# A change to a kernel

A Trainium2 kernel in Tile for eight cores. Each change is traced through the code before it is run; then its result is given, and at the end why.

## The inputs

From the reference program:

~~~python
D_MODEL = 1024
BATCH = 1
SEQ = 256
DEPTH = 1
SSM_EXPAND = 2
D_INNER = SSM_EXPAND * D_MODEL
SSM_HEAD_DIM = 64
SSM_HEADS = D_INNER // SSM_HEAD_DIM
SSM_GROUPS = 4
SSM_STATE = 128
SSM_CONV = 4
SSM_CHUNK = 128
D_CONV = D_INNER + 2 * SSM_GROUPS * SSM_STATE
ATT_HEADS = 16
ATT_HEAD_DIM = 64
ATT_KV_GROUPS = 4
ATT_HPG = ATT_HEADS // ATT_KV_GROUPS
ATT_WIDTH = ATT_HEADS * ATT_HEAD_DIM
KV_WIDTH = ATT_KV_GROUPS * ATT_HEAD_DIM
CMP_BLOCK = 32
CMP_STRIDE = 16
CMP_HIDDEN = 256
SLC_BLOCK = 64
SLC_TOPK = 16
WINDOW = 512
ATT_Q_BLOCK = 64
FORCE_BONUS = 1000.0
N_BRANCH = 2
EPS = 1e-6
NEG_INF = -1e30
IN_SIZES = (D_INNER, D_CONV, SSM_HEADS, ATT_WIDTH, 6 * KV_WIDTH, 3 * ATT_HEADS, ATT_WIDTH, N_BRANCH * D_MODEL)
IN_SPLITS = tuple(int(v) for v in np.cumsum(IN_SIZES)[:-1])
IN_TOTAL = int(sum(IN_SIZES))
kernel_name = 'hybrid_ssd_nsa_griffin_block'
_drawn_inputs = setup_float32
def setup_float32(seed: int = 0) -> dict:
    key = jax.random.key(0)
    ks = jax.random.split(key, 24)
    nl = DEPTH
    def nrm(k, shape, sd):
        return jax.random.normal(k, shape, jnp.float32) * sd
    dt0 = jnp.exp(jax.random.uniform(ks[9], (nl, SSM_HEADS), jnp.float32, math.log(1e-3), math.log(1e-1)))
    fan_cmp = CMP_BLOCK * ATT_HEAD_DIM
    return {
        'x': nrm(ks[0], (BATCH, SEQ, D_MODEL), 1.0),
        'c': nrm(ks[1], (BATCH, D_MODEL), 1.0),
        'w_ada': nrm(ks[2], (nl, D_MODEL, 3 * D_MODEL), 0.5 * D_MODEL ** -0.5),
        'b_ada': nrm(ks[3], (nl, 3 * D_MODEL), 0.01),
        'g_pre': 1.0 + nrm(ks[4], (nl, D_MODEL), 0.05),
        'g_post': 1.0 + nrm(ks[5], (nl, D_MODEL), 0.05),
        'w_in': nrm(ks[6], (nl, D_MODEL, IN_TOTAL), D_MODEL ** -0.5),
        'conv_w': nrm(ks[7], (nl, SSM_CONV, D_CONV), SSM_CONV ** -0.5),
        'conv_b': nrm(ks[8], (nl, D_CONV), 0.01),
        'dt_bias': dt0 + jnp.log(-jnp.expm1(-dt0)),
        'a_log': jnp.log(jax.random.uniform(ks[10], (nl, SSM_HEADS), jnp.float32, 1.0, 16.0)),
        'd_skip': 1.0 + nrm(ks[11], (nl, SSM_HEADS), 0.1),
        'g_ssm_norm': 1.0 + nrm(ks[12], (nl, D_INNER), 0.05),
        'w_ssm_out': nrm(ks[13], (nl, D_INNER, D_MODEL), D_INNER ** -0.5),
        'cmp_pos_k': nrm(ks[14], (nl, CMP_BLOCK, ATT_HEAD_DIM), 0.1),
        'cmp_w1_k': nrm(ks[15], (nl, fan_cmp, CMP_HIDDEN), fan_cmp ** -0.5),
        'cmp_w2_k': nrm(ks[16], (nl, CMP_HIDDEN, ATT_HEAD_DIM), CMP_HIDDEN ** -0.5),
        'cmp_pos_v': nrm(ks[17], (nl, CMP_BLOCK, ATT_HEAD_DIM), 0.1),
        'cmp_w1_v': nrm(ks[18], (nl, fan_cmp, CMP_HIDDEN), fan_cmp ** -0.5),
        'cmp_w2_v': nrm(ks[19], (nl, CMP_HIDDEN, ATT_HEAD_DIM), CMP_HIDDEN ** -0.5),
        'w_nsa_out': nrm(ks[20], (nl, ATT_WIDTH, D_MODEL), ATT_WIDTH ** -0.5),
        'w_out': nrm(ks[21], (nl, D_MODEL, D_MODEL), D_MODEL ** -0.5),
    }
def setup_float32(seed=0):
    import zlib
    import numpy as np
    out = dict(_drawn_inputs(seed))
    spreads = {}
    factors = {'b_ada': 4.38,
     'conv_b': 8.0,
     'd_skip': 2.923,
     'g_ssm_norm': 2.891,
     'cmp_pos_k': 64.0,
     'cmp_pos_v': 6.157,
     'cmp_w1_k': 5.192,
     'cmp_w2_k': 5.071}
    for name, (base, spread) in spreads.items():
        noise = np.random.default_rng([zlib.crc32(name.encode()), seed]).standard_normal(out[name].shape)
        drawn = base * np.exp(spread * noise) if base else spread * noise
        out[name] = jnp.asarray(drawn.astype(out[name].dtype))
    for name, factor in factors.items():
        out[name] = (out[name] * factor).astype(out[name].dtype)
    return out
def setup_inputs():
    return {k: jnp.asarray(v).astype(jnp.bfloat16) for k, v in setup_float32(0).items()}
~~~

## The kernel

This version passes the check below. Parts that the changes do not touch are left out, as marked.

~~~python
from contextlib import ExitStack
import ml_dtypes
import numpy as np
import concourse.bass as bass
from concourse import mybir
BF = mybir.dt.bfloat16
F32 = mybir.dt.float32
ACT = mybir.ActivationFunctionType
ALU = mybir.AluOpType
AX = mybir.AxisListType
ALL = ("core_a", "core_b", "hbm")
GROUPS = [list(range(8))]
EPS = 1e-6
def input_shard_spec():
    return {
        "w_ada": (None, None, ALL),
        "b_ada": (None, ALL),
        "dt_bias": (None, ALL),
        "a_log": (None, ALL),
        "d_skip": (None, ALL),
        "g_ssm_norm": (None, ALL),
        "w_ssm_out": (None, ALL, None),
# ... lines 23 to 28 left out
def _bf(a):
    return np.ascontiguousarray(np.asarray(a, np.float32).astype(ml_dtypes.bfloat16))
def _consts():
    i = np.arange(128)
    k, l = i[:, None], i[None, :]
    ident = (k == l).astype(np.float32)
# ... lines 35 to 64 left out
    kaug[:, :512] = np.tile(np.arange(256), 2)
# ... lines 66 to 72 left out
def kernel(tc, ins, outs):
    nc = tc.nc
    V, S, G, P, SY = nc.vector, nc.scalar, nc.gpsimd, nc.tensor, nc.sync
# ... lines 76 to 82 left out
    ET = mybir.EngineType
    order = {ET.PE, ET.Activation, ET.DVE, ET.SP, ET.Pool}
    with ExitStack() as st:
# ... lines 86 to 91 left out
        def T(shape, dt, name):
            return sb.tile(shape, dt, name=name)
        def pp():
            return psp.tile([128, 256], F32, name="pp", tag="pp")
        def big(shape, dt):
            return psb.tile(shape, dt, name="big", tag="big")
        def mm(shape, dt):
            return psm.tile(shape, dt, name="mm", tag="mm")
        ada = T([128, 8, 3], F32, "ada")
        kva = T([64, 8, 272], BF, "kva")
        hg = T([128, 8, 60], BF, "hg")
# ... lines 103 to 111 left out
        sem_of = {t.name: cc.sems[i] for i, t in enumerate(shared)}
        def exchange(out, in_, pattern="R p f -> S p R f", kind="repeat", view=None):
            sem = sem_of[out.name]
            dst = out[:] if view is None else view
            inc = cc.remote_dma_broadcast_einops(dst, in_, remote_sem=sem, **{kind: pattern})
            cc.wait_inc(sem, inc, acquire=[dst])
# ... lines 118 to 121 left out
        pid = SY.partition_id()
        pidg = G.partition_id()
        pidv = V.partition_id()
# ... lines 125 to 134 left out
        ident = T([128, 128], BF, "ident")
        vc8 = T([8, 128], BF, "vc8")
        S.dma_start(out=vc8[:], in_=ins["c"][0].rearrange("(k p) -> k p", p=128))
        S.dma_start(out=ident[:], in_=ident_d[:, :])
        bada = T([1, 384], BF, "bada")
        S.dma_start(out=bada[:], in_=ins["b_ada"][:, :])
        vt_in = T([34, 128], BF, "vt_in")
        S.dma_start(out=vt_in[0:8, :], in_=ins["g_pre"][0].rearrange("(k p) -> k p", p=128))
# ... lines 143 to 151 left out
        G.dma_start(out=vt_in[8:16, :], in_=ins["g_post"][0].rearrange("(k p) -> k p", p=128))
        G.dma_start(out=vt_in[32:34, :], in_=ins["g_ssm_norm"][0].rearrange("(k p) -> k p", p=128))
        pos_in = T([4, 128], BF, "pos_in")
        G.dma_start(out=pos_in[:, 0:64], in_=ins["cmp_pos_k"][0])
        G.dma_start(out=pos_in[:, 64:128], in_=ins["cmp_pos_v"][0])
        win = ins["w_in"][0].rearrange("(k p) n -> p k n", p=128)
# ... lines 158 to 162 left out
        def load(out, in_, ahead=6):
            d = SY.dma_start(out=out, in_=in_)
            if out.free_size() * out.partition_size() < 60000:
                return
            if len(flight) >= ahead:
                tc.add_manual_dep(d.ins, flight[-ahead].ins.name, sync_dep, reason="bounded queue")
            flight.append(d)
        def load_halves(out, in_, ahead=6):
            n = out.shape[1] // 2
            for q in range(2):
                load(out[:, n * q : n * q + n], in_[:, n * q : n * q + n], ahead)
        w_kvc = T([128, 8, 64], BF, "w_kvc")
        kv_off = 6176 + (pid % 2) * 256 + g * 64
        load(w_kvc[:], win[:, :, bass.ds(kv_off, 64)])
        w_t = T([128, 8, 10], BF, "w_t")
        load(w_t[:, :, 0:4], win[:, :, bass.ds(pid * 4 + 5120, 4)])
        dtb = T([128, 4], BF, "dtb")
        load(dtb[:], ins["dt_bias"][0:1, :].broadcast_to([128, 4]))
        alog = T([128, 4], BF, "alog")
        load(alog[:], ins["a_log"][0:1, :].broadcast_to([128, 4]))
        w_kk = T([128, 8, 2, 64], BF, "w_kk")
        w_q = T([128, 8, 128], BF, "w_q")
        load_halves(w_q, win[:, :, bass.ds(pid * 128 + 5152, 128)])
        qaT = T([66, 2, 256], BF, "qaT")
        kaT = T([66, 528], BF, "kaT")
        load(qaT[64:66], qaug_d[bass.ds(pid, 1), :, :, :])
        load(kaT[64:66, :], kaug_d[:, :])
        for b in range(2):
            load(w_kk[:, :, b, :], kvv[:, :, 1 + b, 0, bass.ds(g, 1), :])
        ct = T([128, 930], BF, "ct")
        load(ct[:], ct_d[:, :])
        cb = T([1, 512], BF, "cb")
        load(cb[:, 0:256], ins["conv_b"][:, bass.ds(pid * 256, 256)])
        load(
            cb[:, 256:512].rearrange("o (a n) -> o a n", a=2),
            ins["conv_b"][:, 2048:3072].rearrange("o (a g n) -> o a g n", a=2, g=4)[:, :, bass.ds(g, 1), :],
        )
        w_bc = [T([128, 8, 128], BF, f"w_bc{a}") for a in range(2)]
        for a in range(2):
            for q in range(2):
                load(w_bc[a][:, 4 * q : 4 * q + 4], bcv[:, 4 * q : 4 * q + 4, a, bass.ds(g, 1), :])
        w1 = {}
        w2 = {}
        for n in "kv":
            w1[n] = T([128, 2, 256], BF, "w1" + n)
            load(w1[n][:], ins["cmp_w1_" + n][0].rearrange("(i p) h -> p i h", p=128))
            w2[n] = T([128, 2, 64], BF, "w2" + n)
            load(w2[n][:], ins["cmp_w2_" + n][0].rearrange("(a p) d -> p a d", p=128))
        w_xs = T([128, 8, 256], BF, "w_xs")
        for q in range(2):
            load(w_xs[:, 4 * q : 4 * q + 4], win[:, 4 * q : 4 * q + 4, bass.ds(pid * 256 + 2048, 256)])
        w_vv = T([128, 8, 2, 64], BF, "w_vv")
        w_z = T([128, 8, 256], BF, "w_z")
        load_halves(w_z, win[:, :, bass.ds(pid * 256, 256)])
        for b in range(2):
            load(w_vv[:, :, b, :], kvv[:, :, 1 + b, 1, bass.ds(g, 1), :])
        load(w_t[:, :, 4:10], win[:, :, bass.ds(pid * 6 + 7712, 6)])
        w_za = T([128, 8, 128], BF, "w_za")
        load_halves(w_za, win[:, :, bass.ds(pid * 128 + 7760, 128)])
        w_so = T([128, 2, 1024], BF, "w_so")
        load_halves(w_so, ins["w_ssm_out"][0].rearrange("(j p) n -> p j n", p=128))
        w_mg = [T([128, 8, 128], BF, f"w_mg{a}") for a in range(2)]
        for a in range(2):
            load_halves(w_mg[a], mgv[:, :, a, bass.ds(pid, 1), :])
        w_no = T([128, 8, 128], BF, "w_no")
        load_halves(w_no, ins["w_nsa_out"][0].rearrange("(k p) n -> p k n", p=128))
        et = T([8, 2, 128], BF, "et")
        load(et[:], e_d[:, :, :])
        bst = T([128, 128], F32, "bst")
        load(bst[:], bs_d[:, :])
        xq = T([128, 256], BF, "xq")
        for j in range(4):
            load(
                xq[32 * j : 32 * j + 32, :],
                ins["x"][0][bass.ds(pid * 32, 32), 256 * j : 256 * j + 256],
            )
        T0, SL, NEGM, MCB = ct[:, 0:256], ct[:, 256:384], ct[:, 384:512], ct[:, 512:896]
        ones = ct[:, 128:256]
        qa = [qaT[:, h, :] for h in range(2)]
        ka = [kaT[:, 256 * b : 256 * b + 256] for b in range(2)]
        kca = kaT[:, 512:528]
        wps = psa.tile([128, 256], F32, name="acc", tag="acc")
        def warm(n):
            for _ in range(n):
                P.matmul(wps[:], dum[:, 0:128], dum[:], start=True, stop=True)
        warm(15)
        identf = T([128, 128], F32, "identf")
        G.tensor_copy(identf[:], ident[:])
        onerow = T([1, 256], BF, "onerow")
        V.memset(onerow[:], 1.0)
# ... lines 253 to 259 left out
        junk2 = T([128, 1024], BF, "junk2")
        V.tensor_tensor_reduce(junk2[:], x[:, 0, :], x[:, 0, :], 1.0, 0.0, ALU.mult, ALU.add, accum_out=ssx[:, 0:1])
        S.activation(junk[:], x[:, 1, :], ACT.Square, accum_out=ssx[:, 1:2])
        cps = mm([128, 8], BF)
        P.transpose(cps[:], vc8[:], ident[0:8, 0:8])
        cT = T([128, 8], BF, "cT")
        V.tensor_copy(cT[:], cps[:])
        msx = T([128, 2], F32, "msx")
        V.tensor_scalar(msx[:], ssx[:], 1.0 / 1024, EPS, ALU.mult, ALU.add)
        rsx = T([128, 2], F32, "rsx")
        G.tensor_tensor(rsx[:], msx[:], mhalf[:, 0:2], ALU.pow)
# ... lines 271 to 288 left out
        vt = T([128, 34], F32, "vt")
        V.tensor_copy(vt[:], vps[:])
        diag = T([128, 16, 128], BF, "diag")
        def dg(ti, t):
            return (t * 2 + ti) if ti < 2 else (8 + t * 2 + ti - 2)
        def mkdiag(ti):
            for t in range(4):
                i = dg(ti, t)
                (G if ti < 2 else V).tensor_scalar(diag[:, i, :], ident[:], vt[:, 16 + i : 17 + i], None, ALU.mult)
        for ti in (2, 3, 0, 1):
            mkdiag(ti)
        dsk = T([128, 2], BF, "dsk")
# ... lines 301 to 313 left out
        adaf = ada[:].rearrange("p r f -> p (r f)")
# ... lines 315 to 317 left out
        for k in range(8):
# ... lines 319 to 321 left out
            else:
                S.activation(hT[:, k, :], src, ACT.Identity, bias=adaf[:, k : k + 1], scale=s1[:, k : k + 1])
        def projT(w, ps=None):
            ps = pp() if ps is None else ps
            for k in range(8):
                P.matmul(ps[:], w(k), hT[:, k, :], start=(k == 0), stop=(k == 7))
            return ps
        def small(lo, hi):
            tps = mm([128, 2, 6], F32)
            for c in range(2):
                for k in range(8):
                    P.matmul(tps[:, c, 0 : hi - lo], hT[:, k, 128 * c : 128 * c + 128], w_t[:, k, lo:hi], start=(k == 0), stop=(k == 7))
            return tps[:, :, 0 : hi - lo]
        def conv_in(w, ti, dve=False):
            ps = projT(w)
            if dve:
                V.tensor_copy(uc[ti][:, 3:259], ps[:])
            else:
                S.activation(uc[ti][:, 3:259], ps[:], ACT.Copy)
        def conv(ti):
            ps2 = mm([128, 256], F32)
            for t in range(4):
                P.matmul(ps2[:], diag[:, dg(ti, t), :], uc[ti][:, t : t + 256], start=(t == 0), stop=False)
            P.matmul(ps2[:], cb[:, 128 * ti : 128 * ti + 128], onerow[:], start=False, stop=True)
            th = wk.tile([128, 256], F32, name="th", tag="th")
            S.activation(th[:], ps2[:], ACT.Tanh, scale=0.5)
            o = T([128, 256], BF, f"cv{ti}")
            V.scalar_tensor_tensor(o[:], th[:], 1.0, ps2[:], ALU.add, ALU.mult)
            return o
        def silu2(ps, name):
            th = wk.tile([128, 256], F32, name="th", tag="th")
            S.activation(th[:], ps[:], ACT.Tanh, scale=0.5)
            zs = T([128, 256], BF, name)
            V.scalar_tensor_tensor(zs[:], th[:], 1.0, ps[:], ALU.add, ALU.mult)
            return zs
        pps = mm([64, 8], BF)
        for ni in range(2):
            P.transpose(pps[:, 4 * ni : 4 * ni + 4], pos_in[:, 64 * ni : 64 * ni + 64], ident[0:4, 0:4])
        posT = T([64, 8], F32, "posT")
        kvps = pp()
        for k in range(8):
            P.matmul(kvps[0:64, :], w_kvc[:, k, :], hT[:, k, :], start=(k == 0), stop=(k == 7))
        kvraw = T([64, 256], BF, "kvraw")
        S.activation(kvraw[:], kvps[0:64, :], ACT.Copy)
        exchange(kva, kvraw[:], view=kva[:, :, 0:256])
        dps = small(0, 4)
        dtr = T([128, 2, 4], F32, "dtr")
        V.tensor_tensor(dtr[:], dps, dtb[:].unsqueeze(1).broadcast_to([128, 2, 4]), ALU.add)
        dt = T([128, 2, 4], F32, "dt")
        S.activation(dt[:], dtr[:], ACT.Softplus)
        aexp = T([128, 4], F32, "aexp")
        S.activation(aexp[:], alog[:], ACT.Exp)
        qps = projT(lambda k: w_q[:, k, :])
        V.tensor_scalar(qa[0][0:64, :], qps[0:64, :], 0.125, None, ALU.mult)
        V.tensor_scalar(qa[1][0:64, :], qps[64:128, :], 0.125, None, ALU.mult)
        V.tensor_copy(posT[:], pps[:])
        dth = T([128, 2, 4], F32, "dth")
        V.tensor_scalar(dth[:], dt[:], 0.5, None, ALU.mult)
        adt = T([128, 2, 4], F32, "adt")
        V.scalar_tensor_tensor(adt[:], dt[:], -1.0, aexp[:].unsqueeze(1).broadcast_to([128, 2, 4]), ALU.mult, ALU.mult)
        slm = T([128, 2, 4, 128], BF, "slm")
        tr1 = T([128, 4, 128], BF, "tr1")
        def seg_in(c, hs):
            for h in hs:
                (G if c else V).tensor_scalar(slm[:, c, h, :], SL, adt[:, c, h : h + 1], None, ALU.mult)
                if c == 0:
                    S.activation(tr1[:, h, :], T0[:, 0:128], ACT.Copy, scale=adt[:, 1, h : h + 1])
        dec0 = T([128, 4, 256], BF, "dec0")
        dec1 = T([128, 4, 128], BF, "dec1")
        def seg0(hp):
            sg = big([128, 2, 256], F32)
            for q in range(2):
                h = 2 * hp + q
                P.matmul(sg[:, q, :], slm[:, 0, h, :], T0, start=True, stop=False)
                P.matmul(sg[:, q, 128:256], ones, tr1[:, h, :], start=False, stop=True)
            S.activation(dec0[:, 2 * hp : 2 * hp + 2, :], sg[:], ACT.Exp)
        dskh = T([128, 2], F32, "dskh")
        G.tensor_scalar(dskh[:], dsk[:], 0.5, None, ALU.mult)
        ddiag = T([128, 2, 128], BF, "ddiag")
        for j in range(2):
            G.tensor_scalar(ddiag[:, j, :], ident[:], dskh[:, j : j + 1], None, ALU.mult)
        seg_in(1, range(4))
        kps = projT(lambda k: w_kk[:, k].rearrange("p a d -> p (a d)"))
        S.activation(ka[0][0:64, :], kps[0:64, :], ACT.Copy)
        S.activation(ka[1][0:64, :], kps[64:128, :], ACT.Copy)
        Pm = T([128, 2, 2, 2, 256], BF, "Pm")
        Pc = T([128, 2, 2, 16], BF, "Pc")
        rs = T([128, 2, 2, 3], F32, "rs")
        nmx = T([128, 2, 2, 2], F32, "nmx")
        nmc = T([128, 2, 2], F32, "nmc")
        cf = T([128, 2, 2, 3], F32, "cf")
        def score(h, c):
            n = 128 * (c + 1)
            sp = big([128, 2, 256], F32)
            for b in range(2):
                P.matmul(sp[:, b, 0:n], qa[h][:, 128 * c : 128 * c + 128], ka[b][:, 0:n], start=True, stop=False)
                P.matmul(sp[:, b, n - 128 : n], ident[:], NEGM, start=False, stop=True)
            V.tensor_reduce(nmx[:, c, h, :], sp[:, :, 0:n], AX.X, ALU.max, negate=True)
            for b in range(2):
                S.activation(Pm[:, c, h, b, 0:n], sp[:, b, 0:n], ACT.Exp, bias=nmx[:, c, h, b : b + 1], accum_out=rs[:, c, h, 1 + b : 2 + b])
        def cf_scale(h):
            V.reciprocal(cf[:, :, h, 1:3], rs[:, :, h, 1:3])
            V.scalar_tensor_tensor(cf[:, :, h, 1:3], gsig[:, :, h, 1:3], 1.0, cf[:, :, h, 1:3], ALU.add, ALU.mult)
            for c in range(2):
                for b in range(2):
                    n = 128 * (c + 1)
                    V.tensor_scalar(Pm[:, c, h, b, 0:n], Pm[:, c, h, b, 0:n], cf[:, c, h, 1 + b : 2 + b], None, ALU.mult)
        M0 = T([128, 4, 256], BF, "M0")
        M1 = T([128, 4, 128], BF, "M1")
        def mask0(j):
            V.tensor_tensor(M0[:, 2 * j : 2 * j + 2], dec0[:, 2 * j : 2 * j + 2], cbm[:, 0:256].unsqueeze(1).broadcast_to([128, 2, 256]), ALU.mult)
        def mask1(eng, j):
            eng.tensor_tensor(M1[:, 2 * j : 2 * j + 2], dec1[:, 2 * j : 2 * j + 2], cbm[:, 256:384].unsqueeze(1).broadcast_to([128, 2, 128]), ALU.mult)
        conv_in(lambda k: w_bc[0][:, k, :], 2, dve=True)
        score(0, 0)
        conv_in(lambda k: w_bc[1][:, k, :], 3, dve=True)
        bT = conv(2)
        score(0, 1)
        KK = {n: T([128, 2, 4, 15], BF, "KK" + n) for n in "kv"}
        for ni, n in enumerate("kv"):
            src = kva[:, ni:8:2, bass.ds(pidv * 4, 240)].rearrange("p g (j u) -> p u g j", u=16)
            for q in range(2):
                pos = posT[:, 4 * ni + q : 4 * ni + q + 3 : 2].unsqueeze(2).unsqueeze(3).broadcast_to([64, 2, 4, 15])
                V.tensor_tensor(KK[n][64 * q : 64 * q + 64], src[:, q : q + 3 : 2], pos, ALU.add)
        cT2 = conv(3)
        hps = mm([128, 4, 4, 15], F32)
        for ni, n in enumerate("kv"):
            for a in range(2):
                for i in range(2):
                    P.matmul(hps[:, :, 2 * a + ni, :], w1[n][:, i, 128 * a : 128 * a + 128], KK[n][:, i], start=(i == 0), stop=(i == 1))
        hsb = T([128, 4, 2, 60], BF, "hsb")
        S.activation(hsb[:], hps[:].rearrange("p g a j -> p g (a j)").unsqueeze(2).broadcast_to([128, 4, 2, 60]), ACT.Copy)
        exchange(hg, hsb[:].rearrange("p g q f -> p (g q) f"), "R p S f -> S p R f", "rearrange")
        seg_in(0, (0, 1))
        conv_in(lambda k: w_xs[:, k, 0:128], 0)
        score(1, 0)
        conv_in(lambda k: w_xs[:, k, 128:256], 1)
        xs0 = conv(0)
        seg_in(0, (2, 3))
        score(1, 1)
        cbps = mm([128, 384], F32)
        P.matmul(cbps[:, 0:256], bT[:, 0:128], cT2[:], start=True, stop=True)
        P.matmul(cbps[:, 256:384], bT[:, 128:256], cT2[:, 128:256], start=True, stop=True)
        cbm = T([128, 384], BF, "cbm")
        V.tensor_tensor(cbm[:], cbps[:], MCB, ALU.mult)
        seg0(0)
        xs1 = conv(1)
        xsT = [xs0, xs1]
        seg0(1)
        sg = big([128, 4, 128], F32)
        for h in range(4):
            P.matmul(sg[:, h, :], slm[:, 1, h, :], T0[:, 0:128], start=True, stop=True)
        S.activation(dec1[:], sg[:], ACT.Exp)
        mask0(0)
        mask1(G, 1)
        gps = small(4, 10)
        gsig = T([128, 2, 2, 3], F32, "gsig")
        S.activation(gsig[:].rearrange("p c h b -> p c (h b)"), gps, ACT.Tanh, scale=0.5)
        vtps = projT(lambda k: w_vv[:, k].rearrange("p a d -> p (a d)"))
        vT = T([128, 256], BF, "vT")
        S.activation(vT[:], vtps[:], ACT.Copy)
        xtp = big([128, 2, 256], BF)
        for j in range(2):
            for c in range(2):
                P.transpose(xtp[:, c, 128 * j : 128 * j + 128], xsT[j][:, 128 * c : 128 * c + 128], ident[:])
        mask1(V, 0)
        mask0(1)
        xdt = T([128, 2, 4, 64], BF, "xdt")
        for c in range(2):
            V.tensor_tensor(
                xdt[:, c], xtp[:, c, :].rearrange("p (h d) -> p h d", h=4),
                dth[:, c, :].unsqueeze(2).broadcast_to([128, 4, 64]), ALU.mult,
            )
        z0ps = projT(lambda k: w_z[:, k, 0:128])
        cf_scale(0)
        hsum = mm([128, 60], F32)
        for r in range(8):
            P.matmul(hsum[:], ident[:], hg[:, r, :], start=(r == 0), stop=(r == 7))
        hth = T([128, 60], F32, "hth")
        S.activation(hth[:], hsum[:], ACT.Tanh, scale=0.5)
        zs0 = silu2(z0ps, "zs0")
        hid = T([128, 2, 2, 15], BF, "hid")
        V.scalar_tensor_tensor(hid[:].rearrange("p a n j -> p (a n j)"), hth[:], 1.0, hsum[:], ALU.add, ALU.mult)
        z1ps = projT(lambda k: w_z[:, k, 128:256])
        cvps = mm([64, 80], F32)
        for a in range(2):
            P.matmul(cvps[:, 0:15], w2["k"][:, a, :], hid[:, a, 0, :], start=(a == 0), stop=(a == 1))
        for a in range(2):
            P.matmul(cvps[0:15, 16:80], hid[:, a, 1, :], w2["v"][:, a, :], start=(a == 0), stop=(a == 1))
        V.tensor_scalar(kca[0:64, 0:15], cvps[:, 0:15], 0.5, None, ALU.mult)
        vcs = T([15, 64], BF, "vcs")
        V.tensor_scalar(vcs[:], cvps[0:15, 16:80], 0.5, None, ALU.mult)
        cf_scale(1)
        zs1 = silu2(z1ps, "zs1")
        zsl = [zs0, zs1]
        gsh = T([128, 2], F32, "gsh")
        G.tensor_scalar(gsh[:], vt[:, 32:34], 0.5, None, ALU.mult)
        y2 = T([128, 2, 256], BF, "y2")
        yn = T([128, 2, 256], BF, "yn")
        sq = T([128, 2, 256], BF, "sq")
        def ssd(j):
            yp = psa.tile([128, 256], F32, name="acc", tag="acc")
            for q in range(2):
                h = 2 * j + q
                o = yp[64 * q : 64 * q + 64, :]
                P.matmul(o, ddiag[:, j, 64 * q : 64 * q + 64], xsT[j][:], start=True, stop=False)
                P.matmul(o, xdt[:, 0, h, :], M0[:, h, :], start=False, stop=False)
                P.matmul(o[:, 128:256], xdt[:, 1, h, :], M1[:, h, :], start=False, stop=True)
            V.tensor_tensor(y2[:, j, :], yp[:], zsl[j][:], ALU.mult)
            S.activation(sq[:, j, :], y2[:, j, :], ACT.Square)
        pts = []
        def ptrans(h):
            ptp = big([128, 2, 384], BF)
            for b in range(2):
                P.transpose(ptp[:, b, 0:128], Pm[:, 0, h, b, 0:128], ident[:])
                P.transpose(ptp[:, b, 128:256], Pm[:, 1, h, b, 0:128], ident[:])
                P.transpose(ptp[:, b, 256:384], Pm[:, 1, h, b, 128:256], ident[:])
            pt = wk.tile([128, 2, 384], BF, name="pt", tag="pt")
            S.activation(pt[:], ptp[:], ACT.Copy) if h == 0 else V.tensor_copy(pt[:], ptp[:])
            pts.append(pt)
        ssd(0)
        ptrans(0)
        ssd(1)
        for j in range(2):
            V.tensor_scalar(yn[:, j, :], y2[:, j, :], gsh[:, j : j + 1], None, ALU.mult)
        scp = mm([128, 2, 2, 16], F32)
        for c in range(2):
            for h in range(2):
                P.matmul(scp[:, c, h, 0:15], qa[h][:, 128 * c : 128 * c + 128], kca[:, 0:15], start=True, stop=False)
                P.matmul(scp[:, c, h, 0:15], ident[:], ct[:, 896 + 16 * c : 896 + 16 * c + 15], start=False, stop=True)
        V.tensor_reduce(nmc[:], scp[:, :, :, 0:15], AX.X, ALU.max, negate=True)
        for c in range(2):
            for h in range(2):
                S.activation(Pc[:, c, h, 0:15], scp[:, c, h, 0:15], ACT.Exp, bias=nmc[:, c, h : h + 1], accum_out=rs[:, c, h, 0:1])
        vps2 = mm([128, 2, 128], BF)
        for c in range(2):
            P.transpose(vps2[:, c, :], vT[:, 128 * c : 128 * c + 128], ident[:])
        vv = T([128, 2, 128], BF, "vv")
        S.activation(vv[:], vps2[:], ACT.Copy)
        V.reciprocal(cf[:, :, :, 0], rs[:, :, :, 0])
        V.scalar_tensor_tensor(cf[:, :, :, 0], gsig[:, :, :, 0], 1.0, cf[:, :, :, 0], ALU.add, ALU.mult)
        V.tensor_tensor(cf[:, :, :, 0], cf[:, :, :, 0], ct[:, 928:930].unsqueeze(2).broadcast_to([128, 2, 2]), ALU.mult)
        V.tensor_tensor(Pc[:, :, :, 0:15], Pc[:, :, :, 0:15], cf[:, :, :, 0:1].broadcast_to([128, 2, 2, 15]), ALU.mult)
        zaps = projT(lambda k: w_za[:, k, :])
        ptrans(1)
        zas = silu2(zaps, "zas")
        pctp = mm([15, 2, 256], BF)
        for c in range(2):
            for h in range(2):
                P.transpose(pctp[:, h, 128 * c : 128 * c + 128], Pc[:, c, h, 0:15], ident[:])
        pct = T([15, 2, 256], BF, "pct")
        S.activation(pct[:], pctp[:], ACT.Copy)
        ssp = mm([128, 2], F32)
        for c in range(2):
            for j in range(2):
                P.matmul(ssp[:, c : c + 1], sq[:, j, 128 * c : 128 * c + 128], ones[:, 0:1], start=(j == 0), stop=(j == 1))
        ssr = T([128, 2], F32, "ssr")
        ssr_i = S.activation(ssr[:], ssp[:], ACT.Copy)
        exchange(ssg, ssr[:])
        op = psa.tile([128, 256], F32, name="acc", tag="acc")
        for h in range(2):
            pt = pts[h]
            o = op[64 * h : 64 * h + 64, :]
            P.matmul(o, vcs[:], pct[:, h, :], start=True, stop=False)
            for b in range(2):
                P.matmul(o, vv[:, 0, 64 * b : 64 * b + 64], pt[:, b, 0:256], start=False, stop=False)
                P.matmul(o[:, 128:256], vv[:, 1, 64 * b : 64 * b + 64], pt[:, b, 256:384], start=False, stop=(b == 1))
        on = T([128, 256], BF, "on")
        V.scalar_tensor_tensor(on[:], op[:], 0.25, zas[:], ALU.mult, ALU.mult)
        exchange(og, on[:])
        w_o = T([128, 8, 1024], BF, "w_o")
        w_ov = ins["w_out"][0].rearrange("(k p) n -> p k n", p=128)
        for q in range(8):
            load(w_o[:, q : q + 1], w_ov[:, q : q + 1], 3)
        ys = T([128, 8, 2, 128], BF, "ys")
        def ypart(c, mh):
            ps = big([128, 4, 128], F32)
            for j in range(2):
                P.matmul(ps[:].rearrange("p s m -> p (s m)"), yn[:, j, 128 * c : 128 * c + 128], w_so[:, j, 512 * mh : 512 * mh + 512], start=(j == 0), stop=(j == 1))
            dst = ys[:, 4 * mh : 4 * mh + 4, c, :]
            if mh == 0:
                S.activation(dst, ps[:], ACT.Copy)
            else:
                V.tensor_copy(dst, ps[:])
# ... lines 606 to 608 left out
        ypart(1, 1)
        exchange(yr, ys[:].rearrange("p s c m -> p s (c m)"), "R p S f -> S p R f", "rearrange")
        mgs = []
        for a in range(2):
            mps = projT(lambda k: w_mg[a][:, k, :])
            t = T([128, 256], F32, f"mgs{a}")
            S.activation(t[:], mps[:], ACT.Tanh, scale=0.5)
            mgs.append(t)
        msb = T([128, 4, 2], F32, "msb")
        V.tensor_tensor(msb[:], ssg[:, 0:8:2, :], ssg[:, 1:8:2, :], ALU.add)
        V.tensor_scalar(msb[:], msb[:], 1.0 / 2048, EPS, ALU.mult, ALU.add)
        rsb = T([128, 4, 2], F32, "rsb")
        G.tensor_tensor(rsb[:].rearrange("p a b -> p (a b)"), msb[:].rearrange("p a b -> p (a b)"), mhalf[:], ALU.pow)
        dgr = T([128, 4, 2, 128], BF, "dgr")
        for a in range(4):
            for c in range(2):
                if c == 0:
                    S.activation(dgr[:, a, c, :], ident[:], ACT.Copy, scale=rsb[:, a, c : c + 1])
                else:
                    V.tensor_scalar(dgr[:, a, c, :], ident[:], rsb[:, a, c : c + 1], None, ALU.mult)
        ggc = T([128, 8], BF, "ggc")
        V.tensor_tensor(ggc[:], adaf[:, 16:24], vt[:, 8:16], ALU.mult)
        ggp = mm([8, 128], BF)
        P.transpose(ggp[:], ggc[:], ident[:])
        ggr = T([8, 128], BF, "ggr")
        S.activation(ggr[:], ggp[:], ACT.Copy)
        ggbp = mm([128, 256], F32)
        ggb = T([128, 256], F32, "ggb")
        for hf in range(2):
            P.matmul(ggbp[:, 128 * hf : 128 * hf + 128], et[:, hf, :], ggr[:], start=True, stop=True)
        S.activation(ggb[:], ggbp[:], ACT.Copy)
        nps = pp()
        for k in range(8):
            P.matmul(nps[:], w_no[:, k, :], og[:, k, :], start=(k == 0), stop=(k == 7))
        m1 = T([128, 256], BF, "m1")
        V.scalar_tensor_tensor(m1[:], mgs[1][:], 1.0, nps[:], ALU.add, ALU.mult)
        exchange(m1x, m1[:].rearrange("p (s t) -> p s t", s=8), "R p S f -> S p R f", "rearrange")
        yps = big([128, 256], F32)
        for c in range(2):
            for r in range(8):
                P.matmul(yps[:, 128 * c : 128 * c + 128], yr[:, r, 128 * c : 128 * c + 128], dgr[:, r // 2, c, :], start=(r == 0), stop=(r == 7))
        m0 = T([128, 256], BF, "m0")
        V.scalar_tensor_tensor(m0[:], mgs[0][:], 1.0, yps[:], ALU.add, ALU.mult)
        exchange(m0x, m0[:].rearrange("p (s t) -> p s t", s=8), "R p S f -> S p R f", "rearrange")
        ops = psa.tile([128, 256], F32, name="acc", tag="acc")
        for i, mx in enumerate((m1x, m0x)):
            for k in range(8):
                for j in range(4):
                    P.matmul(ops[32 * j : 32 * j + 32, :], mx[:, k, :], w_o[:, k, 256 * j : 256 * j + 256], start=(i == 0 and k == 0), stop=(i == 1 and k == 7), tile_position=(0, 32 * j))
        sso = T([128, 1], F32, "sso")
        S.activation(junk[:, 0:256], ops[:], ACT.Square, accum_out=sso[:])
        t0 = T([128, 256], F32, "t0")
        V.tensor_tensor(t0[:], ops[:], ggb[:], ALU.mult)
        stp = mm([128, 1], F32)
        P.matmul(stp[:], bst[:], sso[:], start=True, stop=True)
        mso = T([128, 1], F32, "mso")
        V.tensor_scalar(mso[:], stp[:], 1.0 / 1024, 4.0 * EPS, ALU.mult, ALU.add)
        rso = T([128, 1], F32, "rso")
        G.tensor_tensor(rso[:], mso[:], mhalf[:, 0:1], ALU.pow)
        fo = T([128, 256], BF, "fo")
        V.scalar_tensor_tensor(fo[:], t0[:], rso[:], xq[:], ALU.mult, ALU.add)
        ov = outs[0][0].rearrange("(r t) (j c) -> j t r c", t=32, j=4)
        for i in range(2):
            exchange(fg[i], fo[64 * i : 64 * i + 64, :])
        for j in range(4):
            (SY, S)[j % 2].dma_start(out=ov[j], in_=fg[j // 2][32 * (j % 2) : 32 * (j % 2) + 32])
~~~

## The check

Each version is built for the chip and then run in the instruction-level simulator with its race detector on. The run must end, and the outputs must be finite and agree with the reference within bounds. A version can fail by a data race, a semaphore race, a deadlock, NaN or inf, wrong values, a read of memory that it has not written, or a refusal by the build. The simulator fills memory that was never written with NaN and refuses most reads of bytes that still belong to an earlier tile. Tile gives a tile its slot at its first write; tiles of one tag take their slots in the order in which the code first writes them, while other ready work may be reordered; a deadlock over slots is found when the kernel is built.

## Change 1, to the kernel above

~~~diff
--- before.py
+++ after.py
@@ -208,6 +208,7 @@
             load(w1[n][:], ins["cmp_w1_" + n][0].rearrange("(i p) h -> p i h", p=128))
             w2[n] = T([128, 2, 64], BF, "w2" + n)
             load(w2[n][:], ins["cmp_w2_" + n][0].rearrange("(a p) d -> p a d", p=128))
+        load(w_t[:, :, 4:10], win[:, :, bass.ds(pid * 6 + 7712, 6)])
         w_xs = T([128, 8, 256], BF, "w_xs")
         for q in range(2):
             load(w_xs[:, 4 * q : 4 * q + 4], win[:, 4 * q : 4 * q + 4, bass.ds(pid * 256 + 2048, 256)])
@@ -216,7 +217,6 @@
         load_halves(w_z, win[:, :, bass.ds(pid * 256, 256)])
         for b in range(2):
             load(w_vv[:, :, b, :], kvv[:, :, 1 + b, 1, bass.ds(g, 1), :])
-        load(w_t[:, :, 4:10], win[:, :, bass.ds(pid * 6 + 7712, 6)])
         w_za = T([128, 8, 128], BF, "w_za")
         load_halves(w_za, win[:, :, bass.ds(pid * 128 + 7760, 128)])
         w_so = T([128, 2, 1024], BF, "w_so")
@@ -384,8 +384,10 @@
         def seg_in(c, hs):
             for h in hs:
                 (G if c else V).tensor_scalar(slm[:, c, h, :], SL, adt[:, c, h : h + 1], None, ALU.mult)
-                if c == 0:
+                if c == 0 and h < 2:
                     S.activation(tr1[:, h, :], T0[:, 0:128], ACT.Copy, scale=adt[:, 1, h : h + 1])
+                elif c == 0:
+                    G.tensor_scalar(tr1[:, h, :], T0[:, 0:128], adt[:, 1, h : h + 1], None, ALU.mult)
         dec0 = T([128, 4, 256], BF, "dec0")
         dec1 = T([128, 4, 128], BF, "dec1")
         def seg0(hp):
@@ -395,11 +397,6 @@
                 P.matmul(sg[:, q, :], slm[:, 0, h, :], T0, start=True, stop=False)
                 P.matmul(sg[:, q, 128:256], ones, tr1[:, h, :], start=False, stop=True)
             S.activation(dec0[:, 2 * hp : 2 * hp + 2, :], sg[:], ACT.Exp)
-        dskh = T([128, 2], F32, "dskh")
-        G.tensor_scalar(dskh[:], dsk[:], 0.5, None, ALU.mult)
-        ddiag = T([128, 2, 128], BF, "ddiag")
-        for j in range(2):
-            G.tensor_scalar(ddiag[:, j, :], ident[:], dskh[:, j : j + 1], None, ALU.mult)
         seg_in(1, range(4))
         kps = projT(lambda k: w_kk[:, k].rearrange("p a d -> p (a d)"))
         S.activation(ka[0][0:64, :], kps[0:64, :], ACT.Copy)
@@ -432,88 +429,6 @@
             V.tensor_tensor(M0[:, 2 * j : 2 * j + 2], dec0[:, 2 * j : 2 * j + 2], cbm[:, 0:256].unsqueeze(1).broadcast_to([128, 2, 256]), ALU.mult)
         def mask1(eng, j):
             eng.tensor_tensor(M1[:, 2 * j : 2 * j + 2], dec1[:, 2 * j : 2 * j + 2], cbm[:, 256:384].unsqueeze(1).broadcast_to([128, 2, 128]), ALU.mult)
-        conv_in(lambda k: w_bc[0][:, k, :], 2, dve=True)
-        score(0, 0)
-        conv_in(lambda k: w_bc[1][:, k, :], 3, dve=True)
-        bT = conv(2)
-        score(0, 1)
-        KK = {n: T([128, 2, 4, 15], BF, "KK" + n) for n in "kv"}
-        for ni, n in enumerate("kv"):
-            src = kva[:, ni:8:2, bass.ds(pidv * 4, 240)].rearrange("p g (j u) -> p u g j", u=16)
-            for q in range(2):
-                pos = posT[:, 4 * ni + q : 4 * ni + q + 3 : 2].unsqueeze(2).unsqueeze(3).broadcast_to([64, 2, 4, 15])
-                V.tensor_tensor(KK[n][64 * q : 64 * q + 64], src[:, q : q + 3 : 2], pos, ALU.add)
-        cT2 = conv(3)
-        hps = mm([128, 4, 4, 15], F32)
-        for ni, n in enumerate("kv"):
-            for a in range(2):
-                for i in range(2):
-                    P.matmul(hps[:, :, 2 * a + ni, :], w1[n][:, i, 128 * a : 128 * a + 128], KK[n][:, i], start=(i == 0), stop=(i == 1))
-        hsb = T([128, 4, 2, 60], BF, "hsb")
-        S.activation(hsb[:], hps[:].rearrange("p g a j -> p g (a j)").unsqueeze(2).broadcast_to([128, 4, 2, 60]), ACT.Copy)
-        exchange(hg, hsb[:].rearrange("p g q f -> p (g q) f"), "R p S f -> S p R f", "rearrange")
-        seg_in(0, (0, 1))
-        conv_in(lambda k: w_xs[:, k, 0:128], 0)
-        score(1, 0)
-        conv_in(lambda k: w_xs[:, k, 128:256], 1)
-        xs0 = conv(0)
-        seg_in(0, (2, 3))
-        score(1, 1)
-        cbps = mm([128, 384], F32)
-        P.matmul(cbps[:, 0:256], bT[:, 0:128], cT2[:], start=True, stop=True)
-        P.matmul(cbps[:, 256:384], bT[:, 128:256], cT2[:, 128:256], start=True, stop=True)
-        cbm = T([128, 384], BF, "cbm")
-        V.tensor_tensor(cbm[:], cbps[:], MCB, ALU.mult)
-        seg0(0)
-        xs1 = conv(1)
-        xsT = [xs0, xs1]
-        seg0(1)
-        sg = big([128, 4, 128], F32)
-        for h in range(4):
-            P.matmul(sg[:, h, :], slm[:, 1, h, :], T0[:, 0:128], start=True, stop=True)
-        S.activation(dec1[:], sg[:], ACT.Exp)
-        mask0(0)
-        mask1(G, 1)
-        gps = small(4, 10)
-        gsig = T([128, 2, 2, 3], F32, "gsig")
-        S.activation(gsig[:].rearrange("p c h b -> p c (h b)"), gps, ACT.Tanh, scale=0.5)
-        vtps = projT(lambda k: w_vv[:, k].rearrange("p a d -> p (a d)"))
-        vT = T([128, 256], BF, "vT")
-        S.activation(vT[:], vtps[:], ACT.Copy)
-        xtp = big([128, 2, 256], BF)
-        for j in range(2):
-            for c in range(2):
-                P.transpose(xtp[:, c, 128 * j : 128 * j + 128], xsT[j][:, 128 * c : 128 * c + 128], ident[:])
-        mask1(V, 0)
-        mask0(1)
-        xdt = T([128, 2, 4, 64], BF, "xdt")
-        for c in range(2):
-            V.tensor_tensor(
-                xdt[:, c], xtp[:, c, :].rearrange("p (h d) -> p h d", h=4),
-                dth[:, c, :].unsqueeze(2).broadcast_to([128, 4, 64]), ALU.mult,
-            )
-        z0ps = projT(lambda k: w_z[:, k, 0:128])
-        cf_scale(0)
-        hsum = mm([128, 60], F32)
-        for r in range(8):
-            P.matmul(hsum[:], ident[:], hg[:, r, :], start=(r == 0), stop=(r == 7))
-        hth = T([128, 60], F32, "hth")
-        S.activation(hth[:], hsum[:], ACT.Tanh, scale=0.5)
-        zs0 = silu2(z0ps, "zs0")
-        hid = T([128, 2, 2, 15], BF, "hid")
-        V.scalar_tensor_tensor(hid[:].rearrange("p a n j -> p (a n j)"), hth[:], 1.0, hsum[:], ALU.add, ALU.mult)
-        z1ps = projT(lambda k: w_z[:, k, 128:256])
-        cvps = mm([64, 80], F32)
-        for a in range(2):
-            P.matmul(cvps[:, 0:15], w2["k"][:, a, :], hid[:, a, 0, :], start=(a == 0), stop=(a == 1))
-        for a in range(2):
-            P.matmul(cvps[0:15, 16:80], hid[:, a, 1, :], w2["v"][:, a, :], start=(a == 0), stop=(a == 1))
-        V.tensor_scalar(kca[0:64, 0:15], cvps[:, 0:15], 0.5, None, ALU.mult)
-        vcs = T([15, 64], BF, "vcs")
-        V.tensor_scalar(vcs[:], cvps[0:15, 16:80], 0.5, None, ALU.mult)
-        cf_scale(1)
-        zs1 = silu2(z1ps, "zs1")
-        zsl = [zs0, zs1]
         gsh = T([128, 2], F32, "gsh")
         G.tensor_scalar(gsh[:], vt[:, 32:34], 0.5, None, ALU.mult)
         y2 = T([128, 2, 256], BF, "y2")
@@ -539,11 +454,93 @@
             pt = wk.tile([128, 2, 384], BF, name="pt", tag="pt")
             S.activation(pt[:], ptp[:], ACT.Copy) if h == 0 else V.tensor_copy(pt[:], ptp[:])
             pts.append(pt)
+        conv_in(lambda k: w_bc[0][:, k, :], 2, dve=True)
+        score(0, 0)
+        KK = {n: T([128, 2, 4, 15], BF, "KK" + n) for n in "kv"}
+        for ni, n in enumerate("kv"):
+            src = kva[:, ni:8:2, bass.ds(pidv * 4, 240)].rearrange("p g (j u) -> p u g j", u=16)
+            for q in range(2):
+                pos = posT[:, 4 * ni + q : 4 * ni + q + 3 : 2].unsqueeze(2).unsqueeze(3).broadcast_to([64, 2, 4, 15])
+                V.tensor_tensor(KK[n][64 * q : 64 * q + 64], src[:, q : q + 3 : 2], pos, ALU.add)
+        conv_in(lambda k: w_bc[1][:, k, :], 3, dve=True)
+        bT = conv(2)
+        score(0, 1)
+        hps = mm([128, 4, 4, 15], F32)
+        for ni, n in enumerate("kv"):
+            for a in range(2):
+                for i in range(2):
+                    P.matmul(hps[:, :, 2 * a + ni, :], w1[n][:, i, 128 * a : 128 * a + 128], KK[n][:, i], start=(i == 0), stop=(i == 1))
+        hsb = T([128, 4, 2, 60], BF, "hsb")
+        S.activation(hsb[:], hps[:].rearrange("p g a j -> p g (a j)").unsqueeze(2).broadcast_to([128, 4, 2, 60]), ACT.Copy)
+        exchange(hg, hsb[:].rearrange("p g q f -> p (g q) f"), "R p S f -> S p R f", "rearrange")
+        cT2 = conv(3)
+        dskh = T([128, 2], F32, "dskh")
+        G.tensor_scalar(dskh[:], dsk[:], 0.5, None, ALU.mult)
+        ddiag = T([128, 2, 128], BF, "ddiag")
+        for j in range(2):
+            G.tensor_scalar(ddiag[:, j, :], ident[:], dskh[:, j : j + 1], None, ALU.mult)
+        seg_in(0, (0, 1))
+        conv_in(lambda k: w_xs[:, k, 0:128], 0)
+        score(1, 0)
+        conv_in(lambda k: w_xs[:, k, 128:256], 1)
+        gps = small(4, 10)
+        gsig = T([128, 2, 2, 3], F32, "gsig")
+        S.activation(gsig[:].rearrange("p c h b -> p c (h b)"), gps, ACT.Tanh, scale=0.5)
+        xs0 = conv(0)
+        seg_in(0, (2, 3))
+        score(1, 1)
+        cf_scale(0)
+        cbps = mm([128, 384], F32)
+        P.matmul(cbps[:, 0:256], bT[:, 0:128], cT2[:], start=True, stop=True)
+        P.matmul(cbps[:, 256:384], bT[:, 128:256], cT2[:, 128:256], start=True, stop=True)
+        cbm = T([128, 384], BF, "cbm")
+        V.tensor_tensor(cbm[:], cbps[:], MCB, ALU.mult)
+        seg0(0)
+        xs1 = conv(1)
+        xsT = [xs0, xs1]
+        seg0(1)
+        z0ps = projT(lambda k: w_z[:, k, 0:128])
+        mask0(0)
+        ptrans(0)
+        sg = big([128, 4, 128], F32)
+        for h in range(4):
+            P.matmul(sg[:, h, :], slm[:, 1, h, :], T0[:, 0:128], start=True, stop=True)
+        S.activation(dec1[:], sg[:], ACT.Exp)
+        mask1(G, 1)
+        zs0 = silu2(z0ps, "zs0")
+        hsum = mm([128, 60], F32)
+        for r in range(8):
+            P.matmul(hsum[:], ident[:], hg[:, r, :], start=(r == 0), stop=(r == 7))
+        hth = T([128, 60], F32, "hth")
+        S.activation(hth[:], hsum[:], ACT.Tanh, scale=0.5)
+        xtp = big([128, 2, 256], BF)
+        for j in range(2):
+            for c in range(2):
+                P.transpose(xtp[:, c, 128 * j : 128 * j + 128], xsT[j][:, 128 * c : 128 * c + 128], ident[:])
+        z1ps = projT(lambda k: w_z[:, k, 128:256])
+        xdt = T([128, 2, 4, 64], BF, "xdt")
+        for c in range(2):
+            V.tensor_tensor(
+                xdt[:, c], xtp[:, c, :].rearrange("p (h d) -> p h d", h=4),
+                dth[:, c, :].unsqueeze(2).broadcast_to([128, 4, 64]), ALU.mult,
+            )
+        mask1(V, 0)
+        hid = T([128, 2, 2, 15], BF, "hid")
+        V.scalar_tensor_tensor(hid[:].rearrange("p a n j -> p (a n j)"), hth[:], 1.0, hsum[:], ALU.add, ALU.mult)
+        cvps = mm([64, 80], F32)
+        for a in range(2):
+            P.matmul(cvps[:, 0:15], w2["k"][:, a, :], hid[:, a, 0, :], start=(a == 0), stop=(a == 1))
+        for a in range(2):
+            P.matmul(cvps[0:15, 16:80], hid[:, a, 1, :], w2["v"][:, a, :], start=(a == 0), stop=(a == 1))
+        V.tensor_scalar(kca[0:64, 0:15], cvps[:, 0:15], 0.5, None, ALU.mult)
+        vcs = T([15, 64], BF, "vcs")
+        V.tensor_scalar(vcs[:], cvps[0:15, 16:80], 0.5, None, ALU.mult)
+        zs1 = silu2(z1ps, "zs1")
+        zsl = [zs0, zs1]
         ssd(0)
-        ptrans(0)
+        cf_scale(1)
+        zaps = projT(lambda k: w_za[:, k, :])
         ssd(1)
-        for j in range(2):
-            V.tensor_scalar(yn[:, j, :], y2[:, j, :], gsh[:, j : j + 1], None, ALU.mult)
         scp = mm([128, 2, 2, 16], F32)
         for c in range(2):
             for h in range(2):
@@ -553,17 +550,21 @@
         for c in range(2):
             for h in range(2):
                 S.activation(Pc[:, c, h, 0:15], scp[:, c, h, 0:15], ACT.Exp, bias=nmc[:, c, h : h + 1], accum_out=rs[:, c, h, 0:1])
-        vps2 = mm([128, 2, 128], BF)
-        for c in range(2):
-            P.transpose(vps2[:, c, :], vT[:, 128 * c : 128 * c + 128], ident[:])
-        vv = T([128, 2, 128], BF, "vv")
-        S.activation(vv[:], vps2[:], ACT.Copy)
+        vtps = projT(lambda k: w_vv[:, k].rearrange("p a d -> p (a d)"))
+        vT = T([128, 256], BF, "vT")
+        S.activation(vT[:], vtps[:], ACT.Copy)
+        ptrans(1)
         V.reciprocal(cf[:, :, :, 0], rs[:, :, :, 0])
         V.scalar_tensor_tensor(cf[:, :, :, 0], gsig[:, :, :, 0], 1.0, cf[:, :, :, 0], ALU.add, ALU.mult)
         V.tensor_tensor(cf[:, :, :, 0], cf[:, :, :, 0], ct[:, 928:930].unsqueeze(2).broadcast_to([128, 2, 2]), ALU.mult)
         V.tensor_tensor(Pc[:, :, :, 0:15], Pc[:, :, :, 0:15], cf[:, :, :, 0:1].broadcast_to([128, 2, 2, 15]), ALU.mult)
-        zaps = projT(lambda k: w_za[:, k, :])
-        ptrans(1)
+        vps2 = mm([128, 2, 128], BF)
+        for c in range(2):
+            P.transpose(vps2[:, c, :], vT[:, 128 * c : 128 * c + 128], ident[:])
+        vv = T([128, 2, 128], BF, "vv")
+        S.activation(vv[:], vps2[:], ACT.Copy)
+        for j in range(2):
+            V.tensor_scalar(yn[:, j, :], y2[:, j, :], gsh[:, j : j + 1], None, ALU.mult)
         zas = silu2(zaps, "zas")
         pctp = mm([15, 2, 256], BF)
         for c in range(2):
@@ -593,6 +594,17 @@
         w_ov = ins["w_out"][0].rearrange("(k p) n -> p k n", p=128)
         for q in range(8):
             load(w_o[:, q : q + 1], w_ov[:, q : q + 1], 3)
+        ggc = T([128, 8], BF, "ggc")
+        V.tensor_tensor(ggc[:], adaf[:, 16:24], vt[:, 8:16], ALU.mult)
+        ggp = mm([8, 128], BF)
+        P.transpose(ggp[:], ggc[:], ident[:])
+        ggr = T([8, 128], BF, "ggr")
+        S.activation(ggr[:], ggp[:], ACT.Copy)
+        ggbp = mm([128, 256], F32)
+        ggb = T([128, 256], F32, "ggb")
+        for hf in range(2):
+            P.matmul(ggbp[:, 128 * hf : 128 * hf + 128], et[:, hf, :], ggr[:], start=True, stop=True)
+        S.activation(ggb[:], ggbp[:], ACT.Copy)
         ys = T([128, 8, 2, 128], BF, "ys")
         def ypart(c, mh):
             ps = big([128, 4, 128], F32)
@@ -626,17 +638,6 @@
                     S.activation(dgr[:, a, c, :], ident[:], ACT.Copy, scale=rsb[:, a, c : c + 1])
                 else:
                     V.tensor_scalar(dgr[:, a, c, :], ident[:], rsb[:, a, c : c + 1], None, ALU.mult)
-        ggc = T([128, 8], BF, "ggc")
-        V.tensor_tensor(ggc[:], adaf[:, 16:24], vt[:, 8:16], ALU.mult)
-        ggp = mm([8, 128], BF)
-        P.transpose(ggp[:], ggc[:], ident[:])
-        ggr = T([8, 128], BF, "ggr")
-        S.activation(ggr[:], ggp[:], ACT.Copy)
-        ggbp = mm([128, 256], F32)
-        ggb = T([128, 256], F32, "ggb")
-        for hf in range(2):
-            P.matmul(ggbp[:, 128 * hf : 128 * hf + 128], et[:, hf, :], ggr[:], start=True, stop=True)
-        S.activation(ggb[:], ggbp[:], ACT.Copy)
         nps = pp()
         for k in range(8):
             P.matmul(nps[:], w_no[:, k, :], og[:, k, :], start=(k == 0), stop=(k == 7))
~~~

### Trace

1. Hunks in order.
   - The load of `w_t[:, :, 4:10]` moves ahead of `w_xs`.
   - `seg_in` sends `tr1` for h = 2, 3 to GpSimd.
   - `dskh`/`ddiag` are removed here and re-added after `cT2`.
   - The block from `conv_in(... w_bc[0] ...)` to `zsl = [zs0, zs1]` is removed. A reordered copy follows the definition of `ptrans` (tags `pp`, `big`, `mm`, `th`, `pt`).
   - `ptrans(0)`, `cf_scale(0)`, `zaps`, `vtps`, `yn` and `vv` move. `ggc`…`ggb` move ahead of `ys`.

2. Early `w_t` load. `load` appends to `flight` only for pieces of 60000 elements or more. The piece is 128·8·6 = 6144 elements, so the bounded queue is unchanged. `small(4, 10)` reads columns 4 to 9, which this load writes. Settled.

3. `tr1` on GpSimd: `G.tensor_scalar(tr1[:, h, :], T0[:, 0:128], adt[:, 1, h : h + 1], ...)`. All operands are in SBUF, so the PSUM prohibition that the Trainium skill states for GpSimd is not touched. `seg_in(0, (0, 1))` writes h = 0, 1 on ScalarE, and `seg_in(0, (2, 3))` writes h = 2, 3 on GpSimd. Both precede `seg0(0)` and `seg0(1)`, so all four `tr1` rows exist.

4. Names used at call time. `cf_scale(0)` needs `gsig`; its `S.activation(gsig...)` now stands after the second `w_xs` projection, before `cf_scale(0)`. It also reads `rs[:, :, 0, 1:3]`, written by `score(0, 0)` and `score(0, 1)`. `cf_scale(1)` follows `score(1, 0)` and `score(1, 1)`. `ptrans(0)` follows `cf_scale(0)`, and `ptrans(1)` follows `cf_scale(1)`, so both transposes take scaled `Pm`.

5. Does a held `pp` slot form a cycle? `zaps` is written, then `vtps`, and `zas = silu2(zaps, "zas")` comes later. By its operands, the reader of `zaps` needs only a `th` tile and `zaps`; nothing in its data depends on `vT` or `vtps`. `z0ps` is read by `zs0` before `z1ps` is written. The bufs counts are in left-out lines; likely these orders give no cycle.

6. `pt` tiles: the write order stays h = 0, then h = 1, and both live until `op`, as `pts` requires. The `big` tiles between them (`sg`, `xtp`) are each emptied by `dec1` and `xdt`, neither of which waits for the later tile.

7. `KK` reads `kva` after `exchange(kva, ...)` and `posT` after its copy. `hg` is exchanged before `hsum` reads it. `ddiag` is rebuilt before `ssd(0)`. `ggb` reads `adaf`, `vt`, `et`, all written earlier.

8. The removed block has four mask calls: `mask0(0)`, `mask1(G, 1)`, `mask1(V, 0)`, `mask0(1)`. Which come back? The added lines hold `mask0(0)` after `z0ps`, `mask1(G, 1)` after `dec1`, and `mask1(V, 0)` after `xdt`. After that last call the next added line is `hid = T(...)`. Is `mask0(1)` anywhere else, for instance near `ssd(1)`? The added lines there are `ssd(0)`, `cf_scale(1)`, `zaps`, `ssd(1)`; no such call exists.

9. Writers of `M0`: only `V.tensor_tensor(M0[:, 2 * j : 2 * j + 2], ...)` in `mask0`. With j = 0 alone it writes heads 0 and 1. `M0` is `[128, 4, 256]` BF, so heads 2 and 3, that is 2·256·2 = 1024 bytes per partition, have no writer.

10. Readers: `P.matmul(o, xdt[:, 0, h, :], M0[:, h, :], ...)` with h = 2j + q.
   - `ssd(0)`: h = 0, 1, both written.
   - `ssd(1)`: h = 2, 3, neither written.
   The tile has its slot from `mask0(0)`, so no build-time slot fault stands in the way. `dec0[:, 2:4]` is computed by `seg0(1)` and then has no reader, which confirms the lost call.

11. Consequence: the moving operand for heads 2 and 3 is memory that this kernel never wrote, NaN in the simulator. It would go through `yp`, `y2[:, 1]`, `sq`, `ssr`, the `ssg` exchange and on to the output. `M1` is complete: heads 2, 3 on GpSimd, 0, 1 on VectorE.

12. Weighing: slots, names and operand rules showed no fault in the printed lines. The dropped `mask0(1)` is certain on every schedule and is met at the first `M0[:, 2, :]` read in `ssd(1)`. NaN further on is only its result. The forecast is a read of never-written memory.

Verdict before the run: it reads memory that it has not written, or goes out of bounds (chance of passing: 3 in 100).

### Result

The version read memory that it had not written, or went out of bounds.

~~~text
concourse.bass_interp.WorkerFailure: Worker process crashed during simulation: 1 (exit code 1), 2 (exit code 1), 3 (exit code 1), 4 (exit code 1), 5 (exit code 1), 6 (exit code 1), 7 (exit code 1), 8 (exit code 1)
Worker 1 raised RuntimeError: Attempt to read data for sbuf tensor M0_457 (id: 89) accessed memory that's uninitialized
(The other workers' errors are in this exception's `raised`, and on stderr.)
~~~

## Trying a fix

Steps 8 to 10 found it. The message names sbuf tensor `M0_457` as uninitialized; worker 1 reports it, and workers 1 to 8 all crashed. That is `M0`, whose heads 2 and 3 lost their only writer with `mask0(1)`. The repair has to put that call back before `ssd(1)`, after `seg0(1)` and `cbm`.

~~~diff
--- before.py
+++ after.py
@@ -526,4 +526,5 @@
             )
         mask1(V, 0)
+        mask0(1)
         hid = T([128, 2, 2, 15], BF, "hid")
         V.scalar_tensor_tensor(hid[:].rearrange("p a n j -> p (a n j)"), hth[:], 1.0, hsum[:], ALU.add, ALU.mult)
~~~

The restored call writes `M0[:, 2:4]` from `dec0[:, 2:4]` and `cbm`, both written earlier, so `ssd(1)` reads written bytes. It adds no tile and touches no PSUM. The remaining risk is a fault that the first one hid: the reordered `pp`, `big` and `mm` tiles, the earlier `hg` exchange, or values after the moves. The build already completed with these orders, and the trace found no second missing writer, so a pass is likely. Chance of passing: 90 in 100.

The patched version passed the check.

The patched version passed, so `mask0(1)` supplies `M0[:, 2:4]` in time for `ssd(1)`; it was not run on a chip. The patch cures the fault with the missing product itself. It adds no data wait beyond those of that call's own reads and writes, and gives up no part of the change. The pass covers the moved blocks together, so no hunk is proven alone.

## Why change 1 failed

The rule that decides the case, that bytes must be written before they are read, comes from the check. The same `ssd` lines stand in the passing kernel, where `mask0(1)` before `xdt` protected them.

By the code a chip would be harmed too: those matmuls would add the product with whatever bytes the slot held in place of the masked decay. Not run there.

The trace in hindsight. Steps 8 to 10 decided it: they matched the mask calls against the removed block and followed the gap to its readers.

Step 8 has one slip: "The added lines there are `ssd(0)`, `cf_scale(1)`, `zaps`, `ssd(1)`". Only `cf_scale(1)` and `zaps` are added; the two `ssd` calls are unchanged lines. The finding does not depend on it.

The recounted numbers hold: 128·8·6 = 6144, and 2·256·2 = 1024 bytes. Step 5 judged the `pp` order without the pool's buffer counts, which are left out. The patched version's pass, with one line more, shows that these orders build and run in the simulator with the buffer counts in use. No second fault showed.

To carry over. When a block of a kernel is moved and reordered, match every helper call with its arguments between the removed and the added lines. Where a helper fills one part of a tile per call, check that the calls left cover each index that the readers use.
